# A change to a kernel

A Trainium2 kernel in raw Bass. Each change is traced through the code before it is run; then its result is given, and at the end why.

## The inputs

From the reference program:

~~~python
D_MODEL = 2048
BATCH = 1
SEQ = 256
DEPTH = 2
EPS = 1e-6
LRU_HEADS = 12
LRU_HEAD_DIM = 128
LRU_WIDTH = LRU_HEADS * LRU_HEAD_DIM
CONV_WIDTH = 4
LRU_C = 8.0
DIL_PATTERNS = ((128, 1), (512, 4), (2048, 16))
N_DIL = 3
ATT_HEADS_PER_GROUP = 4
ATT_HEAD_DIM = 128
ATT_HEADS = N_DIL * ATT_HEADS_PER_GROUP
ATT_WIDTH = ATT_HEADS * ATT_HEAD_DIM
ATT_OUT = ATT_HEADS_PER_GROUP * ATT_HEAD_DIM
EVEN_SIZES = (LRU_WIDTH, LRU_WIDTH, ATT_WIDTH, ATT_WIDTH, ATT_WIDTH, ATT_OUT)
EVEN_IN = 2 * LRU_WIDTH + 3 * ATT_WIDTH + ATT_OUT
EVEN_OUT = LRU_WIDTH + ATT_OUT
GLA_HEADS = 4
GLA_DK = 128
GLA_DV = 256
GLA_KW = GLA_HEADS * GLA_DK
GLA_VW = GLA_HEADS * GLA_DV
GLA_RANK = 16
GLA_TAU = 16.0
GLA_CHUNK = 64
SG_GROUPS = 4
SG_GROUP_DIM = 256
SG_WIDTH = SG_GROUPS * SG_GROUP_DIM
SG_CHUNK = 128
ODD_SIZES = (GLA_KW, GLA_KW, GLA_VW, GLA_RANK, GLA_VW, SG_WIDTH, SG_WIDTH, SG_WIDTH)
ODD_IN = 2 * GLA_KW + 2 * GLA_VW + GLA_RANK + 3 * SG_WIDTH
ODD_OUT = GLA_VW + SG_WIDTH
def setup_inputs(seed=0):
    out = dict(first_inputs(seed))
    for name, value in second_inputs(seed + 1).items():
        if name != "x":
            out[name + "_2"] = value
    return out
def setup_inputs(seed=0):
    import zlib
    import numpy as np
    out = dict(_drawn_inputs(seed))
    spreads = {}
    factors = {'hgrn_norm_g_2': 8.0, 'gdn_norm_g_2': 8.0, 'nsa_cmp_pos_2': 6.089}
    for name, (base, spread) in spreads.items():
        noise = np.random.default_rng([zlib.crc32(name.encode()), seed]).standard_normal(out[name].shape)
        drawn = base * np.exp(spread * noise) if base else spread * noise
        out[name] = __import__('jax').numpy.asarray(drawn.astype(out[name].dtype))
    for name, factor in factors.items():
        out[name] = (out[name] * factor).astype(out[name].dtype)
    return out
~~~

## The kernel

This version passes the check below. Parts that the changes do not touch are left out, as marked.

~~~python
from contextlib import ExitStack
import numpy as np
import concourse.bass as bass
from concourse import mybir
F32 = mybir.dt.float32
F32R = mybir.dt.float32r
I32 = mybir.dt.int32
ALU = mybir.AluOpType
ACT = mybir.ActivationFunctionType
AX = mybir.AxisListType
MUL, ADD, SUB, MAX, MIN = ALU.mult, ALU.add, ALU.subtract, ALU.max, ALU.min
D = 2048
EPS = 1e-6
SQ = 128.0 ** -0.5
NRAW = 3
# ... lines 16 to 22 stand in the diff
C_ID = 0
C_ZERO = 128
# ... lines 25 to 34 left out
COL_AT = {}
# ... lines 36 to 71 left out
def bc(ap, shape):
    return ap.to_broadcast(shape)
# ... lines 74 to 142 left out
        self.sq = sb("sq", [128, 512])
        self.rb = sb("rb", [128, 256])
        self.banks = [ctx.enter_context(nc.psum_tensor(f"ps{i}", [128, 512], F32))[:, :] for i in range(8)]
        self.ident = self.cst[:, C_ID:C_ID + 128]
        self.tri = self.cst[:, C_TRI:C_TRI + 128]
        self.one = self.cst[:, C_ONE:C_ONE + 128]
# ... lines 149 to 163 left out
        at, _ = COL_AT[name]
        return self.col[:, at + i:at + i + n]
    def lev(self, level):
        return self.cst[:, C_LEV + level * 128:C_LEV + (level + 1) * 128]
    def cell(self, n, *key):
        if key not in self.cells:
            self.cells[key] = self.st_n
            self.st_n += n
            assert self.st_n <= 768
        at = self.cells[key]
        return self.st[:, at:at + n]
# ... lines 175 to 181 left out
        self.l1_gb = sb("gb", [128, 4, 256])
# ... lines 183 to 196 left out
        self.l2_gd = sb("gd", [128, 2, 1024])
        self.l2_ee = sb("e", [128, 2, 1024])
        self.l2_at = sb("at", [128, 1024])
        self.l2_ac = sb("ac", [128, 512])
        self.l2_hn = sb("hn", [128, 1024])
# ... lines 202 to 208 left out
        at = [0]
        def take(n):
            o = at[0]
            at[0] += n
            assert at[0] <= 20864, at
            return ar[:, o:o + n]
        self.l3_gn = take(256)
        self.l3_sm = take(128)[:, 0:96].rearrange("p (a n) -> p a n", a=2)
        oall = take(4096)
        self.l3_o = [oall[:, i * 1024:(i + 1) * 1024].rearrange("p (a n) -> p a n", a=2) for i in range(4)]
# ... lines 219 to 221 left out
        self.l3_vb = take(1024).rearrange("p (a n) -> p a n", a=2)
        self.l3_kb = take(1024)
        self.l3_dt = take(1536)
        self.l3_lt = take(1536)
        self.l3_at = take(1536)
        self.l3_tm = take(1024)
        self.l3_tt = take(1024)
# ... lines 229 to 232 left out
        at[0] = base
        self.l3_k, e1, e2, self.l3_ha = (take(1024) for _ in range(4))
        self.l3_hc = take(512)
        self.l3_e = [e1, e2, take(1024)]
        at[0] = base + 8704
        qfv = [zm[:, 0:3072], take(3072)]
        self.l3_q, self.l3_f = ([qfv[g][:, i * 1024:(i + 1) * 1024] for g in range(2)] for i in range(2))
        self.l3_v = [qfv[g][:, 2048:3072].rearrange("p (a n) -> p a n", a=2) for g in range(2)]
        self.l3_m = zm.rearrange("p (a n) -> p a n", a=2)
        self.l3_ho = self.l3_k.rearrange("p (a n) -> p a n", a=2)
# ... lines 243 to 252 left out
        self.l4_kw = sb("kw", [128, 4, 256])
# ... lines 254 to 276 left out
        self.rate = (1, 1)
# ... lines 278 to 280 left out
    def wait_ge(self, *event):
        if event not in self.k.value:
            assert not self.k.counted, event
            return
        name, n = self.k.value[event]
        if self.seen.get(name, 0) < n:
            self.seen[name] = n
            self.e.wait_ge(self.k.sem(name), n)
    def up(self, name, *key, frees=()):
        self.last = self.k.add(name, 1, key)
        for b in frees:
            self.k.value["free", b.i, b.n] = self.last
        return self.k.sem(self.last[0]), 1
# ... lines 294 to 304 left out
    def bank(self, *key):
        return self.k.banks[key]
    def bg(self, gen, rate=(1, 1)):
        self.bgs.append(gen)
        self.rate = rate
# ... lines 310 to 338 left out
    def proj(self, n_tiles):
        for _ in range(2 * n_tiles):
            self.ahead()
            self.used += 1
            self.tick()
# ... lines 344 to 376 left out
        for i, (tt, n0, n1) in enumerate(((0, 0, 2), (0, 2, 4), (1, 0, 2), (1, 2, 3), (1, 3, 4))):
# ... lines 378 to 385 left out
        self.e.tensor_tensor(m.cell(n, "rs", *key), m.cell(n, "var", *key), m.cst[:, C_HALF:C_HALF + n],
                             ALU.pow).then_inc(*self.up("rstd", *key))
# ... lines 388 to 391 left out
    def headnorm(self, nh, tag):
        for tt in range(2):
            self.rsqrt(nh, tag, tt)
# ... lines 395 to 411 left out
        for tt in range(2):
# ... lines 413 to 418 left out
        L4 = m.l3_lt.rearrange("p (h b t) -> p h b t", h=4, b=3)
# ... lines 420 to 470 left out
class Scalar(Lane):
# ... lines 472 to 490 left out
        acc = m.cell(8, "ss", norm)[:, 4 * tt + nb:4 * tt + nb + 1]
# ... lines 492 to 502 left out
        for tt in range(2):
# ... lines 504 to 509 left out
        for nb in range(4):
# ... lines 511 to 533 left out
        for _ in range(6):
# ... lines 535 to 550 left out
        for nb in range(4):
# ... lines 552 to 563 left out
    def boundary(self, tag, part, nbs, src, root, norm=None, name=None):
        sq = lambda nb, tt: self.square(root, tt, nb, src[:, tt, nb * 512:(nb + 1) * 512], "out", tag, part, nb, tt)
        self.ahead()
        self.feed()
        for nb in nbs:
# ... lines 569 to 571 left out
        for nb in nbs[:-1]:
# ... lines 573 to 584 left out
    def turn(self, tag, c0, nch, read):
        m, e = self.m, self.e
        for c in range(0, nch, 2):
            self.wait_ge("turn", tag, c)
            self.wait_ge(*read(c))
            b = self.bank("turn", tag, c)
            e.activation(m.xhi[:, c0 + c:c0 + c + 2, :], halves(b.t), ACT.Copy).then_inc(*self.up("turn_hi", tag, c))
            yield
    def to_lhs(self, tag, src, c, n, *events):
        m = self.m
# ... lines 595 to 606 stand in the diff
            self.proj(len(ks))
            ns = slice(nb * 512, (nb + 1) * 512)
            for tt in range(2):
                xs = (m.x if dst is None else dst)[:, tt, ns]
                if dst is not None and first:
                    self.wait_ge("acc", tag, part, nb)
                    b = self.bank("acc", tag, part, nb, tt)
                    e.activation(xs, b.t, ACT.Copy).then_inc(*self.up("evicted", tag, nb, tt, frees=[b]))
                if last:
                    self.square(norm, tt, nb, xs, "out", tag, part, nb, tt)
    def headnorm(self, tag, o, nh, dv, sq, *events):
        n = nh * dv
        for tt in range(2):
            for event in events:
                self.wait_ge(*event)
            out = sq[tt] if isinstance(sq, list) else sq[:, tt * n:(tt + 1) * n]
            self.e.activation(out, o[:, tt, :], ACT.Square).then_inc(*self.up("hn_sq", tag, tt))
            yield
# ... lines 625 to 638 stand in the diff
                        b = self.bank("da_mm", tag, 8, g)
# ... lines 640 to 645 stand in the diff
                yield
                self.wait_ge("da_o", tag, tt, g)
                b = self.bank("da_o", tag, tt, g)
                e.activation(o[:, tt, g * dv:(g + per) * dv], b.t, ACT.Copy).then_inc(
                    *self.up("da_out", tag, tt, g, frees=[b]))
    def ln_set(self):
        self.e.preload_act_table_set(LNEXP)
# ... lines 653 to 663 left out
        for nb in range(3):
# ... lines 665 to 670 left out
        e.activation(s1, s1, ACT.Exp, scale=-1.0).then_inc(*self.up("lam_exp"))
# ... lines 672 to 675 left out
        self.rate = R1[1]
        self.sigmoids(1, m.l1_gb, "l1_gb")
        for nb in range(3):
# ... lines 679 to 685 left out
        for nb in range(6):
# ... lines 687 to 698 left out
        for nb in range(n):
# ... lines 700 to 785 left out
        for nb in range(2):
# ... lines 787 to 796 left out
        self.rate = (1, 1)
# ... lines 798 to 807 left out
    def tokens(self, tag, dst, last=False):
        for nb in range(2):
# ... lines 810 to 819 left out
        o, Ac = m.l2_ee, m.l2_ac
# ... lines 821 to 833 left out
        for tt in range(2):
# ... lines 835 to 847 left out
        e.activation(ab, ab, ACT.Exp, scale=-1.0).then_inc(*self.up("gla_exp"))
# ... lines 849 to 858 left out
        for tt in range(2):
# ... lines 860 to 864 left out
        for tt in range(2):
            self.wait_ge("evicted", "l2_vd", 1, 1)
            e.activation(m.l2_vd[:, tt, :], m.l2_vd[:, tt, :], ACT.Gelu_apprx_tanh).then_inc(*self.up("l2_gelu_v", tt))
        for tt in range(2):
# ... lines 869 to 881 left out
        for tt in range(2):
            self.wait_ge("evicted", "l2_u", 1, 1)
            e.activation(m.l2_u[:, tt, :], m.l2_u[:, tt, :], ACT.Gelu_apprx_tanh).then_inc(*self.up("l2_gelu_u", tt))
        for tt in range(2):
# ... lines 886 to 888 left out
        for tt in range(2):
# ... lines 890 to 892 left out
    def layer3(self):
# ... lines 894 to 897 left out
        for H in range(2):
# ... lines 899 to 909 left out
            self.bg(self.gdn(H), R3[0] if H == 0 else (1, 1))
            if H:
# ... lines 912 to 936 stand in the diff
        self.ends("l3")
# ... lines 938 to 941 left out
    def block_tokens(self, dst, tag, nb, z=None):
        self.proj(4)
        while z is not None and ("z", z) not in self.f:
            self.step()
        self.wait_ge("scale_x2")
# ... lines 947 to 953 stand in the diff
            dst = m.l3_qk[:, 4 * part:4 * part + 4, :] if part < 2 else m.l3_vt
            for c0 in (0, 2):
                for ch in (c0, c0 + 1):
# ... lines 957 to 961 left out
                    e.activation(dst[:, ch, :], m.l3_z[:, part * 4 + ch, 0:256], ACT.Copy,
                                 scale=m.c("gdn_conv", part * 8 + H * 4 + ch)).then_inc(*self.up("conv0", H, part, ch))
# ... lines 964 to 967 left out
    def gdn(self, H):
        m, e = self.m, self.e
        qk, sm, DT, AT, Tm, U = m.l3_qk, m.l3_sm, m.l3_dt, m.l3_at, m.l3_tm, m.l3_mx
        if H:
            yield from self.conv(1)
        for part in range(3):
            self.wait_ge("conv", H, part, 3, 3)
# ... lines 975 to 984 stand in the diff
            self.wait_ge("small_T")
            b = self.bank("small_T")
            e.activation(bsv, b.t[:, 0:128].rearrange("p (a n) -> p a n", a=2)[:, :, 0:16], ACT.Copy).then_inc(
                *self.up("small", 0, frees=[b]))
            self.sq_turned = ("small_T",)
            self.ln_set()
# ... lines 991 to 1009 stand in the diff
                dst = DT[:, (g % 3) * 512:(g % 3) * 512 + 512]
# ... lines 1011 to 1052 left out
        e.activation(U[:, 512:1024], b.t, ACT.Copy).then_inc(*self.up("gd_u", H, 1, frees=[b]))
        self.f.add("mid")
        yield
        for tt in range(2):
# ... lines 1057 to 1067 stand in the diff
        yield
        self.ln_set()
        self.wait_ge("hg", g, "floor")
# ... lines 1071 to 1083 stand in the diff
            self.proj(4)
            if tag == "l4_vs":
                self.wait_all("f0")
                self.wait_ge("rstd", "x4")
# ... lines 1088 to 1108 left out
        self.rate = R4[1]
# ... lines 1110 to 1178 left out
        for tt in range(2):
# ... lines 1180 to 1191 left out
        for half, blocks in enumerate((range(0, 6), range(6, 11))):
# ... lines 1193 to 1234 left out
class Vector(Lane):
# ... lines 1236 to 1242 left out
    def mean_root(self, n, scale, *key):
        m = self.m
        self.wait_ge("sum", *key)
        self.e.tensor_scalar(m.cell(n, "var", *key), m.cell(n, "sum", *key), scale, EPS, MUL, ADD).then_inc(
            *self.up("var", *key))
# ... lines 1248 to 1250 left out
        self.e.tensor_reduce(m.cell(2, "sum", norm), m.cell(8, "ss", norm).rearrange("p (a n) -> p a n", a=2), AX.X,
                             ADD).then_inc(*self.up("sum", norm))
# ... lines 1253 to 1265 left out
        for tt in range(2):
# ... lines 1267 to 1315 left out
        for _ in range(6):
# ... lines 1317 to 1338 left out
        e.tensor_tensor(s, r, m.cell(2, "rs", "x2"), MUL).then_inc(*self.up("scale_x2"))
# ... lines 1340 to 1370 left out
        self.e.tensor_reduce(m.cell(1, "sum", norm, tt), m.cell(8, "ss", norm)[:, 4 * tt:4 * tt + 4], AX.X, ADD).then_inc(
            *self.up("sum", norm, tt))
        self.mean_root(1, 1.0 / D, norm, tt)
    def boundary(self, tag, part, nbs, src, root, gpost, loaded, out, norm=None, name=None):
        self.ahead()
        self.feed()
        for nb in nbs:
            self.add(src, tag, part, nb, 0, "acc0")
        for nb in nbs[:-1]:
            self.gain(src, nb, 0, root, gpost, loaded)
        self.root(root, 0)
        for nb in nbs[:-1]:
# ... lines 1383 to 1407 left out
        for nb in nbs:
# ... lines 1409 to 1412 left out
        for nb, tt in ((2, 1), (3, 0), (3, 1)):
            self.post(src, root, out, nb, tt)
        self.used += 4
    def evict(self, out, tag, nb, q, scale=None):
        m = self.m
        self.wait_ge("acc", tag, nb)
        b = self.bank("acc", tag, nb, q)
        o = out if len(out.shape) == 3 else halves(out)
        r = bc(m.rb[:, :].unsqueeze(1), [128, 2, 256])
        if scale is None:
            t = self.e.tensor_tensor(o, halves(b.t), r, MUL)
        else:
            t = self.e.scalar_tensor_tensor(out=o, in0=halves(b.t), scalar=scale, in1=r, op0=MUL, op1=MUL)
        t.then_inc(*self.up("scaled", tag, nb, q, frees=[b]))
# ... lines 1427 to 1430 left out
    def turn(self, tag, c0, nch):
        m = self.m
        for c in range(0, nch, 2):
            self.wait_ge("turn_hi", tag, c)
            b = self.bank("turn", tag, c)
            s = slice(c0 + c, c0 + c + 2)
            self.e.tensor_tensor(m.xlo[:, s, :], halves(b.t), m.xhi[:, s, :].bitcast(F32), SUB).then_inc(
                *self.up("turn_lo", tag, c, frees=[b]))
            yield
# ... lines 1440 to 1444 left out
    def add(self, dst, tag, part, nb, tt, event="acc"):
# ... lines 1446 to 1449 left out
    def out_part(self, tag, part, ks, dst=None, last=False, first=True, norm=None, gpost=None, loaded=None, held=False):
        for nb in range(2 if held else 4):
# ... lines 1452 to 1469 left out
        self.e.scalar_tensor_tensor(out=xs, in0=src[:, tt, ns], scalar=m.cell(1, "rs", norm, tt), in1=xs, op0=MUL,
                                    op1=ADD).then_inc(*self.up("x_post", tag, nb, tt))
    def headnorm(self, tag, o, nh, dv, gb, gate, sq, *events):
        m, e = self.m, self.e
        n = nh * dv
        for tt in range(2):
            s = sq[tt] if isinstance(sq, list) else sq[:, tt * n:(tt + 1) * n]
            self.wait_ge("hn_sq", tag, tt)
            e.tensor_reduce(m.cell(nh, "sum", tag, tt), s.rearrange("p (h e) -> p h e", h=nh), AX.X, ADD).then_inc(
                *self.up("sum", tag, tt))
            self.mean_root(nh, 1.0 / dv, tag, tt)
            yield
        for tt in range(2):
            r = m.cell(nh, "rs", tag, tt)
            oo = o[:, tt, :].rearrange("p (h e) -> p h e", h=nh)
            self.wait_ge("rstd", tag, tt)
            e.tensor_tensor(oo, oo, bc(r.unsqueeze(2), [128, nh, dv]), MUL).then_inc(*self.up("hn", tag, tt, 0))
            if tag == "gla":
                yield
            self.wait_ge("hn", tag, tt, 0)
            for event in events:
                self.wait_ge(*event)
            g = gb if gb.shape[1] == n else bc(gb.unsqueeze(1), [128, nh, dv])
            w = o[:, tt, :] if gb.shape[1] == n else oo
            e.tensor_tensor(w, w, g, MUL).then_inc(*self.up("hn", tag, tt, 1))
            yield
# ... lines 1496 to 1501 stand in the diff
        for event in events:
            self.wait_ge(*event)
        e.memset(At[:, 0:nI * 128], 0.0).then_inc(*self.up("da_zero", tag))
        for now in skew(9, 4):
            for s, it in now:
# ... lines 1507 to 1509 left out
                if s == 0 and it > 1:
                    B, w = r3(b), nh * 256 // (2 * h)
# ... lines 1512 to 1521 left out
                if s == 3 and it == 0:
                    self.wait_ge("da_zero", tag)
                    for g in range(nI // 4):
                        self.wait_ge("da_mm", tag, it, 4 * g)
                        bk = self.bank("da_mm", tag, it, 4 * g)
                        e.copy_predicated(At[:, g * 512:(g + 1) * 512].rearrange("p (i t) -> p i t", i=4),
# ... lines 1528 to 1534 stand in the diff
                    n = 64 // h
                    split = lambda ap: ap.rearrange("p (i m n) -> p i m n", i=nI, n=h)
                    e.copy_predicated(At[:, 0:nI * 128].rearrange("p (i m n) -> p i m n", i=nI, n=2 * h)[:, :, :, h:2 * h],
# ... lines 1538 to 1544 stand in the diff
        gain = lambda c: m.c("ev_norm", c)
# ... lines 1546 to 1558 left out
        for nb in range(3):
# ... lines 1560 to 1575 left out
        self.rate = R1[1]
        self.silu_blocks(1, m.l1_gb, "l1_gb")
        for nb in range(3):
            self.proj(4)
        self.finish()
        for tag, dst, scale in (("l1_q", m.l1_r, SQ), ("l1_k", m.l1_i, None)):
# ... lines 1582 to 1598 left out
        for nb in range(n):
# ... lines 1600 to 1704 left out
        for tag, dst, scale in (("l2_q", m.l2_q, SQ), ("l2_k", m.l2_k, None)):
# ... lines 1706 to 1718 left out
        self.rate = (1, 1)
        for nb in range(4):
# ... lines 1721 to 1733 left out
        b, At, q, k = m.l2_b[:, :], m.l2_at[:, :], m.l2_q[:, :], m.l2_k[:, :]
# ... lines 1735 to 1741 left out
        B = pairs(b, 64)
# ... lines 1743 to 1786 left out
        b, at = m.l2_b, m.l2_at
# ... lines 1788 to 1816 left out
        vd, vt, W, u, gd = m.l2_vd, m.l2_vt, m.l2_w, m.l2_u, m.l2_gd
# ... lines 1818 to 1820 left out
        for tt in range(2):
# ... lines 1822 to 1831 left out
        for tt in range(2):
            z = vd[:, tt, :].rearrange("p (g e) -> p g e", g=4)
            self.wait_ge("gate_sq", tt)
            e.tensor_reduce(m.cell(4, "sum", "gate", tt), vt[:, tt, :].rearrange("p (g e) -> p g e", g=4), AX.X,
                            ADD).then_inc(*self.up("sum", "gate", tt))
# ... lines 1837 to 1839 left out
            e.tensor_tensor(z, z, bc(m.cell(4, "rs", "gate", tt).unsqueeze(2), [128, 4, 256]), MUL).then_inc(
                *self.up("gate_v", tt, 0))
# ... lines 1842 to 1869 left out
    def layer3(self):
# ... lines 1871 to 1882 left out
        for H in range(2):
# ... lines 1884 to 1903 left out
            self.bg(self.gdn(H), R3[0] if H == 0 else (1, 1))
            if H:
# ... lines 1906 to 1916 stand in the diff
                        self.wait_ge("conv", 1, i, 3, 3)
# ... lines 1918 to 1936 stand in the diff
        self.bg(self.entry_post("x3", "l3", "norm02"))
        self.ends("l3")
    def conv(self, H, parts=(0, 1, 2)):
        m, e = self.m, self.e
        for part in parts:
            dst = m.l3_qk[:, 4 * part:4 * part + 4, :] if part < 2 else m.l3_vt
            for c0 in (0, 2):
                for j in range(1, 4):
                    for ch in (c0, c0 + 1):
# ... lines 1946 to 1950 left out
                        e.scalar_tensor_tensor(out=d, in0=m.l3_z[:, part * 4 + ch, j:j + 256],
                                               scalar=m.c("gdn_conv", j * 24 + part * 8 + H * 4 + ch), in1=d, op0=MUL,
                                               op1=ADD).then_inc(*self.up("conv", H, part, ch, j))
                    if j == 2:
                        yield
# ... lines 1956 to 1961 stand in the diff
        Tm, Tt = m.l3_tm, m.l3_tt
# ... lines 1963 to 1967 left out
        if H == 0:
            bsv, ld, sp = sm[:, :, 32:48], sm[:, :, 0:8], sm[:, :, 16:24]
            be = sm[:, :, 8:16]
            self.wait_ge("small", 2)
            e.tensor_scalar(be, be, 1.0, None, ADD).then_inc(*self.up("small_v", "one"))
            self.wait_ge("small_v", "one")
            e.reciprocal(be, be).then_inc(*self.up("small_v", "beta"))
            e.tensor_tensor(ld, bsv[:, :, 0:8], bc(m.c("dt_bias", 0, 8).unsqueeze(1), [128, 2, 8]), ADD).then_inc(
                *self.up("small_v", "dt"))
# ... lines 1977 to 1989 stand in the diff
            bk = self.bank("gd_vT", H, hh)
            self.wait_ge("gd_vT", H, hh)
            for i in range(2):
                for tt in range(2):
                    h = hh + i
# ... lines 1995 to 2000 stand in the diff
                    x2 = qk[:, 2 * g:2 * g + 2, :].rearrange("p c n -> p (c n)")
                    self.wait_ge("gd_root", H, g)
                    e.scalar_tensor_tensor(out=x2, in0=x2, scalar=SQ if g < 2 else 1.0,
                                           in1=DT[:, (g % 3) * 512:(g % 3) * 512 + 512], op0=MUL, op1=MUL).then_inc(
# ... lines 2005 to 2032 left out
        for bi in (0, 2):
            e.tensor_tensor(d4[:, :, bi, :], d4[:, :, bi, :], bc(m.tri.unsqueeze(1), [128, 4, 128]), MUL).then_inc(
                *self.up("gd_tri", H, bi))
        self.wait_ge("gd_tri", H, 2)
        for now in skew(8, 2):
            for s, i in now:
                if s == 1:
                    h, w = i % 4, i // 4
                    bk = self.bank("gd_prods", H, i)
# ... lines 2042 to 2057 stand in the diff
            yield
            w = 1 << level
            if level < 6:
# ... lines 2061 to 2064 left out
                e.tensor_tensor(first(Tm, w), first(Tm, w), packed(b.t, w), SUB).then_inc(
# ... lines 2066 to 2068 left out
            e.tensor_tensor(later(Tt, w), later(Tt, w), packed(b.t, w), SUB).then_inc(*self.up("gd_tt", H, level, frees=[b]))
# ... lines 2070 to 2072 left out
        self.wait_ge("gd_lu", H)
        e.tensor_tensor(vb[:, 1, :], vb[:, 1, :], bk.t, SUB).then_inc(*self.up("gd_v1", H, frees=[bk]))
# ... lines 2075 to 2091 stand in the diff
        for h in range(4):
            s = slice(h * 256, (h + 1) * 256)
            hh = g * 4 + h
            e.tensor_scalar(f[:, s], f[:, s], oml[:, hh:hh + 1], lb[:, hh:hh + 1], MUL, ADD).then_inc(
                *self.up("hg", g, "f", h))
        yield
        self.wait_ge("hg", g, "f", 3)
        self.wait_ge("end", "act", before)
        self.wait_ge("end", "pe", before)
        e.tensor_scalar(K, f, -1.0, 1.0, MUL, ADD).then_inc(*self.up("hg", g, "k"))
        e.tensor_scalar(At, f, 2.0 ** -63, None, MAX).then_inc(*self.up("hg", g, "floor"))
        self.wait_ge("scaled", "l3_q", g, 1)
        e.tensor_tensor(later(m.l3_e[0], 1), later(m.l3_q[g], 1), later(f, 1), MUL).then_inc(*self.up("da_mul", tag, 1))
        yield
        self.wait_ge("hg_ln", g)
        self.wait_ge("da_mul", tag, 1)
        self.wait_ge("hg", g, "k")
        for h in range(4):
            s = slice(h * 256, (h + 1) * 256)
            e.tensor_tensor_scan(f[:, s], At[:, s], At[:, s], 0.0, ADD, ALU.bypass).then_inc(*self.up("hg", g, "cum", h))
# ... lines 2112 to 2122 stand in the diff
        for i, (tag, dst) in enumerate((("l4_kc", m.l4_kc), ("l4_vc", m.l4_vc), ("l4_ks", m.l4_ks), ("l4_kw", m.l4_kw))):
            self.proj(4)
# ... lines 2125 to 2278 left out
class Tensor(Lane):
# ... lines 2280 to 2283 left out
    def take(self, ring, *key):
        i = self.turns[ring] % 4 + (0 if ring == "acc" else 4)
        self.turns[ring] += 1
        b = Bank(i, self.uses[i], self.m.banks[i])
        self.uses[i] += 1
        self.k.banks[key] = b
        if b.n:
            self.wait_ge("free", i, b.n - 1)
        return b
    def mm(self, out, l, r, start=True, stop=True):
        return self.e.matmul(out, l, r, start=start, stop=stop, skip_group_check=True)
# ... lines 2295 to 2407 left out
        def turn(piece):
            if piece == 2:
                self.entry_tile(norm, tag, 0, (2, 3))
            if piece == 3:
                self.entry_tile(norm, tag, 1, range(4))
# ... lines 2413 to 2466 left out
    def turn(self, tag, src, nch, *event):
        m = self.m
        for c in range(0, nch, 2):
            b = self.take("ps", "turn", tag, c)
            self.wait_ge(*event)
            for i in range(2):
                for tt in range(2):
                    t = self.e.transpose(b.t[:, i * 256 + tt * 128:i * 256 + tt * 128 + 128],
                                         src[:, tt, (c + i) * 128:(c + i + 1) * 128], m.ident)
            t.then_inc(*self.up("turn", tag, c))
            yield
# ... lines 2478 to 2493 left out
    def decay_attention(self, tag, q, k, v, nh, dv, E, At, Ac, v_in, *events):
        nI = nh * 2
        for now in skew(9, 4):
            for s, it in now:
# ... lines 2498 to 2506 left out
                if 0 < it < 8:
# ... lines 2508 to 2511 left out
                    t.then_inc(*self.up("da_mm", tag, it, 0))
                    continue
                for g in range(0, nI if it < 8 else nh, 4):
# ... lines 2515 to 2517 left out
                        t = self.mm(bk.t[:, i * 128:(i + 1) * 128], inst(l, x), inst(r, y), start=i == 0)
# ... lines 2519 to 2524 stand in the diff
        for tt in range(2):
            for g in range(0, nh, per):
                bk = self.take("ps", "da_o", tag, tt, g)
# ... lines 2528 to 2535 left out
    def layer1(self):
# ... lines 2537 to 2542 left out
        block = lambda tag, nb, i, mode: self.project((tag, nb), "ev_in", range(i * 4, i * 4 + 4), mode, x)
# ... lines 2544 to 2720 left out
    def layer3(self):
        m = self.m
        x = self.normed("x2")
        block = lambda tag, nb, i, mode: self.project((tag, nb), "ab_in", range(i * 4, i * 4 + 4), mode, x)
        for H in range(2):
# ... lines 2726 to 2734 left out
            self.bg(self.gdn(H), R3[0] if H == 0 else (1, 1))
            if H:
# ... lines 2737 to 2762 stand in the diff
        self.ends("l3")
# ... lines 2764 to 2770 left out
    def gdn(self, H):
        m, tr = self.m, self.e.transpose
        qk, sm, LT, AT, kb, vb, Mx, Tm, Tt = (m.l3_qk, m.l3_sm, m.l3_lt, m.l3_at, m.l3_kb, m.l3_vb, m.l3_mx, m.l3_tm,
                                              m.l3_tt)
        hs = lambda h: slice(h * 128, (h + 1) * 128)
# ... lines 2776 to 2779 left out
        yield
# ... lines 2781 to 2792 stand in the diff
            for i in range(2):
                for tt in range(2):
# ... lines 2795 to 2800 stand in the diff
                if s == 1:
                    bk = self.take("ps", "gd_ss", H, g)
                    self.wait_ge("gd_sq", H, g)
                    self.mm(bk.t, m.one, m.l3_dt[:, (g % 3) * 512:(g % 3) * 512 + 512]).then_inc(*self.up("gd_ss", H, g))
# ... lines 2805 to 2899 left out
    def hgrn(self, g):
        m = self.m
        for i in range(3):
            yield
        yield from self.decay_attention(f"hg{g}", m.l3_q[g], m.l3_k, m.l3_v[g], 4, 128, m.l3_e, m.l3_ha, m.l3_hc,
                                        ("evicted", "l3_v", g, 1), ("scaled", "l3_q", g, 1), ("hg", g, "cum", 3))
        yield
# ... lines 2907 to 2912 stand in the diff
        block = lambda tag, nb, i, mode, head=None: self.project((tag, nb), "nsa_in", range(i * 4, i * 4 + 4), mode, x,
# ... lines 2914 to 3046 left out
def schedule():
# ... lines 3048 to 3051 left out
    def blocks(name, bs):
        for b in bs:
            tiles(name, range(4 * b, 4 * b + 4))
    def small(name, n):
# ... lines 3056 to 3060 left out
    for part in ("1", "2", "3", "f0", "4", "f1"):
# ... lines 3062 to 3064 left out
        if part == "2":
            blocks("od_in", [0, 1])
            small("od_alr", 16)
            blocks("od_in", [2, 3, 8, 9, 4, 5, 6, 7, 10, 11])
            outs("od_out", [[0, 1], [2, 3]])
# ... lines 3070 to 3076 stand in the diff
            small("nsa_small", 48)
            blocks("nsa_in", [0, 1, 2, 3])
# ... lines 3079 to 3086 left out
def build(nc, a, out):
    with ExitStack() as ctx:
# ... lines 3089 to 3095 left out
        block = ctx.enter_context(nc.Block())
# ... lines 3097 to 3171 left out
~~~

## The check

Each version is built for the chip and then run in the instruction-level simulator with its race detector on. The run must end, and the outputs must be finite and agree with the reference within bounds. A version can fail by a data race, a semaphore race, a deadlock, NaN or inf, wrong values, a read of memory that it has not written, or a refusal by the build. The simulator fills memory that was never written with NaN and refuses most reads of bytes that still belong to an earlier tile.

## Change 1, to the kernel above

~~~diff
--- before.py
+++ after.py
@@ -16,7 +16,7 @@
 NSPLIT = 5
 R1 = ((1, 2), (1, 1), (1, 1))
 R4 = ((7, 5), (4, 3))
-R3 = ((5, 3), (4, 3), (6, 5))
+R3 = ((5, 3), (7, 4), (1, 1), (6, 5))
 TILE = 2048
 HALF = 1024
 LNEXP = "natural_log_exp_and_others"
@@ -595,12 +595,12 @@
         for event in events:
             self.wait_ge(*event)
         self.e.activation(m.xhi[:, c:c + n, :], src, ACT.Copy).then_inc(*self.up("lhs_hi", tag, c))
-    def evict(self, out, tag, nb, q, scale=None):
+    def evict(self, out, tag, nb, q, scale=None, func=ACT.Copy):
         self.wait_ge("acc", tag, nb)
         b = self.bank("acc", tag, nb, q)
         src = halves(b.t) if len(out.shape) == 3 else b.t
         kw = {} if scale is None else {"scale": scale}
-        self.e.activation(out, src, ACT.Copy, **kw).then_inc(*self.up("evicted", tag, nb, q, frees=[b]))
+        self.e.activation(out, src, func, **kw).then_inc(*self.up("evicted", tag, nb, q, frees=[b]))
     def out_part(self, tag, part, ks, dst=None, last=False, first=True, norm=None, held=False):
         m, e = self.m, self.e
         for nb in range(2 if held else 4):
@@ -625,14 +625,26 @@
         for tt in range(2):
             yield
             yield
-    def decay_attention(self, tag, o, nh, dv, E, Ac):
+    def decay_attention(self, tag, o, nh, dv, E, At, Ac):
         e = self.e
+        At3 = At.rearrange("p (i t) -> p i t", t=128)
         for now in skew(9, 4):
             for s, it in now:
                 if s == 0 and it > 1:
                     X = E[(it - 1) % 3]
                     self.wait_ge("da_diff", tag, it)
                     e.activation(X, X, ACT.Exp).then_inc(*self.up("da_exp", tag, it))
+                if s == 3 and it in (6, 7):
+                    self.wait_ge("da_mm", tag, it, 0)
+                    self.wait_ge("da_put", tag, it - 1, 0)
+                    b = self.bank("da_mm", tag, it, 0)
+                    src = b.t.rearrange("p (i t) -> p i t", t=64)
+                    h = 1 << (it - 1)
+                    for j in range(64 // h):
+                        ps = slice(2 * h * j, 2 * h * j + h)
+                        up = self.up("da_put", tag, it, 0, frees=[b]) if j == 64 // h - 1 else self.up("da_part", tag)
+                        e.activation(At3[ps, :, 2 * h * j + h:2 * h * j + 2 * h], src[ps, :, j * h:(j + 1) * h],
+                                     ACT.Copy).then_inc(*up)
                 if s == 3 and it == 8:
                     for g in range(nh // 4):
                         self.wait_ge("da_mm", tag, 8, g)
@@ -640,6 +652,8 @@
                         e.activation(Ac[:, g * 512:(g + 1) * 512], b.t, ACT.Copy).then_inc(
                             *self.up("da_cross", tag, g, frees=[b]))
             yield
+        yield
+        yield
         per = 512 // dv
         for tt in range(2):
             for g in range(0, nh, per):
@@ -912,25 +926,26 @@
                 self.f -= {("z", part) for part in range(3)}
         for g in range(2):
             if g:
+                self.block_tokens(m.l3_o[1], "l3_g", 1)
                 while "mid" not in self.f:
                     self.step()
+                self.rate = R3[2]
                 self.wait_ge("gd_o", 1, 1)
             self.block_rows(0 if g == 0 else None)
+            if g == 0:
+                self.rate = R3[1]
             self.block_rows(1 if g == 0 else None)
-            self.rate = R3[1]
             self.block_tokens(m.l3_v[g], "l3_v", g, 2 if g == 0 else None)
-            self.block_tokens(m.l3_o[g], "l3_g", g)
             if g == 0:
+                self.block_tokens(m.l3_o[0], "l3_g", 0)
                 self.bg(self.hgrn(0), R3[1])
         self.finish()
         for g in (2, 3, 0):
-            for _ in self.turn(f"l3_o{g}", 4 * g, 4, lambda c: ("acc", "l3_g", 1)):
+            for _ in self.turn(f"l3_o{g}", 4 * g, 4, lambda c: ("acc", "l3_v", 1)):
                 pass
-        self.bg(self.hgrn(1), R3[2])
+        self.bg(self.hgrn(1), R3[3])
         self.out_part("ab_out", 0, [2, 3, 0], dst=m.l3_m)
         self.finish()
-        for _ in self.turn("l3_o1", 4, 4, lambda c: ("acc", "l3_g", 1)):
-            pass
         self.out_part("ab_out", 1, [1], dst=m.l3_m, last=True, first=False, norm="m3", held=True)
         self.boundary("ab_out", 1, (2, 3), m.l3_m, "m3", "x3", "norm02")
         self.bg(self.entry_post("x3", "l3", "norm02"))
@@ -947,7 +962,8 @@
         for tt in range(2):
             if z is not None:
                 self.wait_ge("conv", 1, z, 3, 3)
-            self.evict(dst[:, tt, :], tag, nb, tt, self.m.cell(2, "scale_x2")[:, tt:tt + 1])
+            self.evict(dst[:, tt, :], tag, nb, tt, self.m.cell(2, "scale_x2")[:, tt:tt + 1],
+                       ACT.Silu if tag == "l3_g" else ACT.Copy)
     def conv(self, H, parts=(0, 1, 2)):
         m, e = self.m, self.e
         for part in parts:
@@ -975,10 +991,6 @@
         e.activation(qk, qk, ACT.Silu).then_inc(*self.up("gd_silu", H, 0))
         yield
         e.activation(m.l3_vt, m.l3_vt, ACT.Silu).then_inc(*self.up("gd_silu", H, 1))
-        o = m.l3_o[2 + H]
-        for tt in range(2):
-            self.wait_ge("evicted", "l3_g", 2 + H, 1)
-            e.activation(o[:, tt, :], o[:, tt, :], ACT.Silu).then_inc(*self.up("gd_gate", H, tt))
         yield
         if H == 0:
             bsv = sm[:, :, 32:48]
@@ -991,19 +1003,21 @@
             e.activation(m.cell(8, "ea"), m.c("a_log", 0, 8), ACT.Exp).then_inc(*self.up("small", 1))
             self.wait_ge("small", 0)
             e.activation(sm[:, :, 8:16], bsv[:, :, 8:16], ACT.Exp, scale=-1.0).then_inc(*self.up("small", 2))
+            yield
             self.wait_ge("small_v", "abs")
             e.activation(sm[:, :, 16:24], sm[:, :, 16:24], ACT.Exp, scale=-1.0).then_inc(*self.up("small", 3))
             self.wait_ge("small", 3)
             e.activation(sm[:, :, 16:24], sm[:, :, 16:24], ACT.Ln, bias=1.0).then_inc(*self.up("small", 4))
-            yield
+        else:
+            self.ln_set()
+        for hh in range(0, 4, 2):
+            yield
+        if H == 0:
             yield
             self.wait_ge("small_sum")
             b = self.bank("small_sum")
             e.activation(sm[:, :, 24:32], b.t[:, 0:16].rearrange("p (a n) -> p a n", a=2), ACT.Copy).then_inc(
                 *self.up("small", 5, frees=[b]))
-        else:
-            self.ln_set()
-        for hh in range(0, 4, 2):
             yield
         for now in skew(4, 3):
             for s, g in now:
@@ -1057,11 +1071,11 @@
             self.wait_ge("gd_o", H, tt)
             b = self.bank("gd_o", H, tt)
             e.activation(m.l3_vb[:, tt, :], b.t, ACT.Copy).then_inc(*self.up("gd_out", H, tt, frees=[b]))
-        yield from self.headnorm(f"gd{H}", m.l3_vb, 4, 128, DT, ("gd_out", H, 1), ("l_gn",))
+        yield from self.headnorm(f"gd{H}", m.l3_vb, 4, 128, DT, ("gd_out", H, 1))
         self.ends(f"gd{H}")
     def hgrn(self, g):
         m, e = self.m, self.e
-        f, At, o = m.l3_f[g], m.l3_ha, m.l3_o[g]
+        f, At = m.l3_f[g], m.l3_ha
         before = "gd1" if g == 0 else "hg0"
         self.wait_ge("scaled", "l3_f", g, 1)
         e.activation(f, f, ACT.Sigmoid).then_inc(*self.up("hg_sig", g))
@@ -1071,13 +1085,12 @@
         e.activation(At, At, ACT.Ln).then_inc(*self.up("hg_ln", g))
         yield
         yield
-        yield from self.decay_attention(f"hg{g}", m.l3_ho, 4, 128, m.l3_e, m.l3_hc)
-        for tt in range(2):
-            self.wait_ge("evicted", "l3_g", g, 1)
-            e.activation(o[:, tt, :], o[:, tt, :], ACT.Silu).then_inc(*self.up("hg_gate", g, tt))
-        yield
-        yield from self.headnorm(f"hg{g}", m.l3_ho, 4, 128, m.l3_e[0], ("da_out", f"hg{g}", 1, 0), ("l_gn",))
+        yield from self.decay_attention(f"hg{g}", m.l3_ho, 4, 128, m.l3_e, At, m.l3_hc)
+        yield
+        yield from self.headnorm(f"hg{g}", m.l3_ho, 4, 128, m.l3_e[0], ("da_out", f"hg{g}", 1, 0))
         self.ends(f"hg{g}")
+        if g:
+            yield from self.turn("l3_o1", 4, 4, lambda c: ("acc", "l3_v", 1))
     def layer4(self):
         m, e = self.m, self.e
         for tag, dst in (("l4_vs", m.l4_vs), ("l4_vw", m.l4_vw)):
@@ -1496,6 +1509,31 @@
             self.wait_ge("hn", tag, tt, 1)
             e.tensor_tensor(o[:, tt, :], o[:, tt, :], gate[:, tt, :], MUL).then_inc(*self.up("hn", tag, tt, 2))
             yield
+    def gated_norm(self, tag, o, gb, n, sq):
+        m, e = self.m, self.e
+        gate = m.l3_o[n]
+        self.wait_ge("evicted", "l3_g", n, 1)
+        self.wait_ge("l_gn")
+        for tt in range(2):
+            g4 = gate[:, tt, :].rearrange("p (h e) -> p h e", h=4)
+            e.tensor_tensor(g4, g4, bc(gb.unsqueeze(1), [128, 4, 128]), MUL).then_inc(*self.up("hn", tag, tt))
+        for tt in range(2):
+            self.wait_ge("hn_sq", tag, tt)
+            e.tensor_reduce(m.cell(4, "sum", tag, tt), sq[:, tt * 512:(tt + 1) * 512].rearrange("p (h e) -> p h e", h=4),
+                            AX.X, ADD).then_inc(*self.up("sum", tag, tt))
+            self.mean_root(4, 1.0 / 128, tag, tt)
+            yield
+        for tt in range(2):
+            r = m.cell(4, "rs", tag, tt)
+            self.wait_ge("rstd", tag, tt)
+            self.wait_ge("hn", tag, tt)
+            for h in range(4):
+                hs = slice(h * 128, (h + 1) * 128)
+                t = e.scalar_tensor_tensor(out=gate[:, tt, hs], in0=o[:, tt, hs], scalar=r[:, h:h + 1], in1=gate[:, tt, hs],
+                                           op0=MUL, op1=MUL)
+            t.then_inc(*self.up("l3_o", n, tt))
+            yield
+            yield
     def decay_attention(self, tag, q, k, b, nh, E, At, *events):
         m, e = self.m, self.e
         nI = nh * 2
@@ -1528,7 +1566,7 @@
                                           bc(m.ident.bitcast(I32).unsqueeze(1), [128, 4, 128]),
                                           bk.t.rearrange("p (i t) -> p i t", i=4)).then_inc(
                             *self.up("da_put", tag, it, g, frees=[bk]))
-                if s == 3 and 0 < it < 8:
+                if s == 3 and 0 < it < 6:
                     self.wait_ge("da_mm", tag, it, 0)
                     self.wait_ge("da_put", tag, it - 1, 1 if it == 1 else 0)
                     bk = self.bank("da_mm", tag, it, 0)
@@ -1538,7 +1576,7 @@
                                       bc(later(m.lev(it - 1), h).bitcast(I32).unsqueeze(1), [128, nI, n, h]),
                                       split(bk.t)).then_inc(*self.up("da_put", tag, it, 0, frees=[bk]))
             yield
-        for tt in range(2):
+        for i in range(4):
             yield
     def layer1(self):
         m, e = self.m, self.e
@@ -1906,11 +1944,13 @@
                 self.f -= {("z", part) for part in range(3)}
         for g in range(2):
             if g:
+                self.proj(4)
                 while "mid" not in self.f:
                     self.step()
-            for i in range(4):
+                self.rate = R3[2]
+            for i in range(3):
                 self.proj(4)
-                while g == 0 and i < 3 and ("z", i) not in self.f:
+                while g == 0 and ("z", i) not in self.f:
                     self.step()
                 if i < 2:
                     if g == 0:
@@ -1918,19 +1958,18 @@
                     for q in range(2):
                         dst = (m.l3_q, m.l3_f)[i][g]
                         self.evict(dst[:, q * 512:(q + 1) * 512], ("l3_q", "l3_f")[i], g, q)
-                if i == 1:
+                if (g, i) == (0, 0):
                     self.rate = R3[1]
             if g == 0:
+                self.proj(4)
                 self.bg(self.hgrn(0), R3[1])
         self.finish()
         for g in (2, 3, 0):
             for _ in self.turn(f"l3_o{g}", 4 * g, 4):
                 pass
-        self.bg(self.hgrn(1), R3[2])
+        self.bg(self.hgrn(1), R3[3])
         self.out_part("ab_out", 0, [2, 3, 0], dst=m.l3_m)
         self.finish()
-        for _ in self.turn("l3_o1", 4, 4):
-            pass
         self.out_part("ab_out", 1, [1], dst=m.l3_m, last=True, first=False, norm="m3", gpost=m.l3_gpost, loaded="l_gbc3",
                       held=True)
         self.boundary("ab_out", 1, (2, 3), m.l3_m, "m3", m.l3_gpost, "l_gbc3", "l3", "x3", "norm02")
@@ -1956,6 +1995,15 @@
                 if c0:
                     self.f.add(("z", part))
                 yield
+    def start_inverse(self, H, tt):
+        m, e = self.m, self.e
+        L4 = m.l3_lt.rearrange("p (h b t) -> p h b t", h=4, b=3)
+        T = m.l3_tt.rearrange("p (h a t) -> p h a t", h=4, a=2)[:, :, tt, :]
+        self.wait_ge("gd_prod", H, 3)
+        e.tensor_tensor(T, L4[:, :, tt * 2, :], bc(m.lev(0).unsqueeze(1), [128, 4, 128]), MUL).then_inc(
+            *self.up("gd_t0", H, tt, 0))
+        self.wait_ge("gd_t0", H, tt, 0)
+        e.tensor_tensor(T, bc(m.ident.unsqueeze(1), [128, 4, 128]), T, SUB).then_inc(*self.up("gd_t0", H, tt, 1))
     def gdn(self, H):
         m, e = self.m, self.e
         qk, sm, DT, LT, AT, kb, vb, Mx = m.l3_qk, m.l3_sm, m.l3_dt, m.l3_lt, m.l3_at, m.l3_kb, m.l3_vb, m.l3_mx
@@ -1977,13 +2025,6 @@
             self.wait_ge("small_v", "dt")
             e.scalar_tensor_tensor(out=sp, in0=ld, scalar=-1.0, in1=ld, op0=MUL, op1=MAX).then_inc(*self.up("small_v", "abs"))
             yield
-            self.wait_ge("small", 4)
-            e.scalar_tensor_tensor(out=ld, in0=ld, scalar=0.0, in1=sp, op0=MAX, op1=ADD).then_inc(*self.up("small_v", "sp"))
-            self.wait_ge("small_v", "sp")
-            e.tensor_tensor(ld, ld, bc(m.cell(8, "ea").unsqueeze(1), [128, 2, 8]), MUL).then_inc(*self.up("small_v", "mul"))
-            self.wait_ge("small_v", "mul")
-            e.tensor_scalar(ld, ld, -1.0, None, MUL).then_inc(*self.up("small_v", "ld"))
-            yield
         self.wait_ge("small_v", "beta")
         for hh in range(0, 4, 2):
             yield
@@ -1995,6 +2036,15 @@
                     e.tensor_scalar(vb[:, tt, h * 128:(h + 1) * 128], bk.t[:, (i * 2 + tt) * 128:(i * 2 + tt + 1) * 128],
                                     sm[:, tt, 8 + hd + h:9 + hd + h], None, MUL).then_inc(
                         *self.up("gd_vb", H, h, tt, frees=[bk] if i and tt else ()))
+        if H == 0:
+            self.wait_ge("small", 4)
+            e.scalar_tensor_tensor(out=ld, in0=ld, scalar=0.0, in1=sp, op0=MAX, op1=ADD).then_inc(*self.up("small_v", "sp"))
+            self.wait_ge("small_v", "sp")
+            e.tensor_tensor(ld, ld, bc(m.cell(8, "ea").unsqueeze(1), [128, 2, 8]), MUL).then_inc(*self.up("small_v", "mul"))
+            self.wait_ge("small_v", "mul")
+            e.tensor_scalar(ld, ld, -1.0, None, MUL).then_inc(*self.up("small_v", "ld"))
+            yield
+            yield
         for now in skew(4, 3):
             for s, g in now:
                 if s == 2:
@@ -2042,16 +2092,9 @@
                     self.wait_ge("gd_prods", H, i)
                     e.tensor_tensor((LT if w == 0 else AT)[:, h * 384:h * 384 + 384], bk.t[:, 0:384],
                                     DT[:, h * 384:h * 384 + 384], MUL).then_inc(*self.up("gd_prod", H, i, frees=[bk]))
-            yield
-        L4 = LT.rearrange("p (h b t) -> p h b t", h=4, b=3)
-        v4 = lambda ap, tt: ap.rearrange("p (h a t) -> p h a t", h=4, a=2)[:, :, tt, :]
-        self.wait_ge("gd_prod", H, 3)
-        for tt in range(2):
-            e.tensor_tensor(v4(Tt, tt), L4[:, :, tt * 2, :], bc(m.lev(0).unsqueeze(1), [128, 4, 128]), MUL).then_inc(
-                *self.up("gd_t0", H, tt, 0))
-            self.wait_ge("gd_t0", H, tt, 0)
-            e.tensor_tensor(v4(Tt, tt), bc(m.ident.unsqueeze(1), [128, 4, 128]), v4(Tt, tt), SUB).then_inc(
-                *self.up("gd_t0", H, tt, 1))
+                    if i in (4, 6):
+                        self.start_inverse(H, (i - 4) // 2)
+            yield
         yield
         for level in range(1, 7):
             yield
@@ -2075,17 +2118,13 @@
         yield
         self.f.add("mid")
         yield
-        o = m.l3_o[2 + H]
-        yield from self.headnorm(f"gd{H}", vb, 4, 128, m.l3_gn[:, 128:256], o, DT, ("l_gn",))
-        for tt in range(2):
-            self.wait_ge("hn", f"gd{H}", tt, 2)
-            e.tensor_copy(o[:, tt, :], vb[:, tt, :]).then_inc(*self.up("l3_o", 2 + H, tt))
+        yield from self.gated_norm(f"gd{H}", vb, m.l3_gn[:, 128:256], 2 + H, DT)
         self.ends(f"gd{H}")
     def hgrn(self, g):
         m, e = self.m, self.e
         f, At, K = m.l3_f[g], m.l3_ha, m.l3_k
         lb, oml = m.cell(8, "lb_b"), m.cell(8, "lb_o")
-        tag, o, oo = f"hg{g}", m.l3_o[g], m.l3_ho
+        tag = f"hg{g}"
         before = "gd1" if g == 0 else "hg0"
         self.wait_ge("hg_sig", g)
         self.wait_ge("lb", 4)
@@ -2112,11 +2151,10 @@
         yield
         yield from self.decay_attention(tag, m.l3_q[g], K, f, 4, m.l3_e, At, ("hg", g, "cum", 3), ("scaled", "l3_q", g, 1))
         yield
-        yield from self.headnorm(tag, oo, 4, 128, m.l3_gn[:, 0:128], o, m.l3_e[0], ("l_gn",))
-        for tt in range(2):
-            self.wait_ge("hn", tag, tt, 2)
-            e.tensor_copy(o[:, tt, :], oo[:, tt, :]).then_inc(*self.up("l3_o", g, tt))
+        yield from self.gated_norm(tag, m.l3_ho, m.l3_gn[:, 0:128], g, m.l3_e[0])
         self.ends(tag)
+        if g:
+            yield from self.turn("l3_o1", 4, 4)
     def layer4(self):
         m, e = self.m, self.e
         self.proj(4)
@@ -2519,6 +2557,8 @@
                     t.then_inc(*self.up("da_mm", tag, it, g))
             yield
         per = 512 // dv
+        yield
+        yield
         self.wait_ge("da_put", tag, 7, 0)
         self.wait_ge("da_cross", tag, nh // 4 - 1)
         self.wait_ge(*v_in)
@@ -2737,26 +2777,27 @@
                 self.f -= {("z", part) for part in range(3)}
         for g in range(2):
             if g:
+                block("l3_g", 1, 7, "A")
                 while "mid" not in self.f:
                     self.step()
-            for i, (tag, at, mode) in enumerate((("l3_q", 0, "B"), ("l3_f", 2, "B"), ("l3_v", 4, "A"), ("l3_g", 6, "A"))):
+                self.rate = R3[2]
+            for i, (tag, at, mode) in enumerate((("l3_q", 0, "B"), ("l3_f", 2, "B"), ("l3_v", 4, "A"))):
                 block(tag, g, at + g, mode)
                 while g == 0 and i < 3 and ("z", i) not in self.f:
                     self.step()
-                if i == 1:
+                if (g, i) == (0, 0):
                     self.rate = R3[1]
             if g == 0:
+                block("l3_g", 0, 6, "A")
                 self.bg(self.hgrn(0), R3[1])
         self.finish()
         for g in (2, 3, 0):
             for _ in self.turn(f"l3_o{g}", m.l3_o[g], 4, "l3_o", g, 1):
                 pass
-        self.bg(self.hgrn(1), R3[2])
+        self.bg(self.hgrn(1), R3[3])
         lhs = lambda k: ("turn_lo", f"l3_o{k // 4}", 2)
         self.out_part("ab_out", 0, "ab_out", [2, 3, 0], lhs)
         self.finish()
-        for _ in self.turn("l3_o1", m.l3_o[1], 4, "l3_o", 1, 1):
-            pass
         self.out_part("ab_out", 1, "ab_out", [1], lhs, held=True)
         self.entry_tile("x3", "l3", 0, (0, 1))
         self.bg(self.entry_post("x3", "l3"))
@@ -2781,12 +2822,6 @@
         if H == 0:
             self.small_first(16, "small_T", "scaled", "l3_small", 0, 0)
             yield
-            bk = self.take("ps", "small_sum")
-            self.wait_ge("small_v", "ld")
-            self.mm(bk.t[:, 0:8], m.tri, sm[:, 0, 0:8])
-            self.mm(bk.t[:, 8:16], m.one, sm[:, 0, 0:8], start=False)
-            self.mm(bk.t[:, 8:16], m.tri, sm[:, 1, 0:8], start=False).then_inc(*self.up("small_sum"))
-            yield
         for hh in range(0, 4, 2):
             bk = self.take("ps", "gd_vT", H, hh)
             self.wait_ge("gd_silu", H, 1)
@@ -2795,6 +2830,14 @@
                     t = tr(bk.t[:, (i * 2 + tt) * 128:(i * 2 + tt + 1) * 128],
                            m.l3_vt[:, hh + i, tt * 128:(tt + 1) * 128], m.ident)
             t.then_inc(*self.up("gd_vT", H, hh))
+            yield
+        if H == 0:
+            yield
+            bk = self.take("ps", "small_sum")
+            self.wait_ge("small_v", "ld")
+            self.mm(bk.t[:, 0:8], m.tri, sm[:, 0, 0:8])
+            self.mm(bk.t[:, 8:16], m.one, sm[:, 0, 0:8], start=False)
+            self.mm(bk.t[:, 8:16], m.tri, sm[:, 1, 0:8], start=False).then_inc(*self.up("small_sum"))
             yield
         for now in skew(4, 3):
             for s, g in now:
@@ -2907,6 +2950,8 @@
         for i in range(6):
             yield
         self.ends(f"hg{g}")
+        if g:
+            yield from self.turn("l3_o1", m.l3_o[1], 4, "l3_o", 1, 1)
     def layer4(self):
         m = self.m
         x = self.normed("x4")
@@ -3070,7 +3115,7 @@
         if part == "3":
             blocks("ab_in", [8, 10, 12, 14])
             small("ab_small", 16)
-            blocks("ab_in", [9, 11, 13, 15, 0, 2, 4, 6, 1, 3, 5, 7])
+            blocks("ab_in", [9, 11, 13, 15, 0, 2, 4, 6, 7, 1, 3, 5])
             outs("ab_out", [[2, 3, 0], [1]])
         if part == "4":
             blocks("nsa_in", [7, 4, 5, 6, 8, 9])
~~~

### Trace

1. Hunks in order.
 - `R3` grows to four rates.
 - Scalar `evict` gains `func`.
 - Scalar `decay_attention` gains `At`, and copies the `da_mm` banks of it 6 and 7 into `At`. Two yields are added.
 - Scalar `layer3`: `l3_g` block 1 moves before "mid", and the turn of `l3_o1` moves into `hgrn(1)`.
 - `block_tokens` uses Silu for `l3_g`.
 - The in-place Silu passes `gd_gate` and `hg_gate` disappear.
 - The later small steps (Vector's sp, mul and ld, Tensor's `small_sum` and Scalar's copy of it) are moved behind the `gd_vT` turns.
 - Vector: `gated_norm` replaces `headnorm` plus `tensor_copy`, the predicated put stops at it 5, and `start_inverse` goes inside the product loop.
 - Tensor: the order of blocks changes, with two yields before `da_o`.
 - `schedule`: `ab_in` order becomes `..., 0, 2, 4, 6, 7, 1, 3, 5`.

2. Does the weight stream match its consumer? For g=0 Tensor projects blocks 0, 2, 4, then `block("l3_g", 0, 6, "A")`. For g=1 it projects `block("l3_g", 1, 7, "A")`, then 1, 3, 5. The stream is 0,2,4,6,7,1,3,5, which is equal. Scalar consumes l3_g 1 first in g=1, and Vector calls `self.proj(4)` there. Each lane makes four block steps per g.

3. Are the rates alike in the lanes? `R3[1]` is set after the first block of g=0 in all lanes. `R3[2]` follows "mid" in all three, and `R3[3]` goes with `hgrn(1)`. The interleaving agrees.

4. Scalar copies, it=6: h=32, 64//h=2. j=0 takes partitions 0:32, columns 32:64 from source columns 0:32. j=1 takes partitions 64:96, columns 96:128 from 32:64. It=7: h=64, partitions 0:64, columns 64:128 from 0:64. The bank holds 512 = 8 x 64 columns, `At` holds 1024 = 8 x 128. Starts are 0 and 64, and ScalarE reads PSUM and writes SBUF legally. Is dropping the mask correct? The old destination is `[..., h:2 * h]` of every block of 2h with source `n=h`. The level mask selects the first-half keys of that same block, if levels mean pairs of halves. The new rectangles are exactly those. The contents of `lev` are left out.

5. Order on `At`: Scalar waits `("da_put", tag, it - 1, 0)`, so it=6 follows Vector's put of it 5 and, through it, the earlier puts and `da_zero`. It=7 waits Scalar's own put of 6. Tensor waits `("da_put", tag, 7, 0)` before `da_o`. The j=0 copy of it=6 increments `da_part`, which nobody waits on. The later copy's completion covers it, since the Trainium skill's PSUM page calls ScalarE's queue strict FIFO. The bank is freed only by the last copy, and for it=7 there is one copy.

6. Does `da_put` now have two producers whose counts mix? Vector makes it 0 (g=0,1) and it 1 to 5, seven increments per tag. Scalar makes two. `up` calls `self.k.add(name, 1, key)` and then takes the semaphore by `self.k.sem(self.last[0])`. If the counter is by name alone and the lanes are counted one after another, Vector's hg0 and hg1 give 1 to 14 and Scalar's four give 15 to 18. Tensor would then wait for 16 when only 9 arrive before `da_o` of hg0, which would hang. If `add` keeps a counter per issuing engine, the counts are Vector 5 -> 7 and Scalar 6 -> 1, and all waits are exact. The printed naming ("small" against "small_v", "evicted" against "scaled") never shows one name in two engines. `add` is left out, and its return of a semaphore name of its own permits either. This stays open.

7. Would a stage wait close a cycle? Scalar at stage 3 of it 6 is in tick 9. Stage 0 of it 8, its last Exp, is in tick 8, so no Exp stands behind the new wait. Vector's put of it 5 needs `da_mm` 5, whose Exp was issued earlier. No cycle.

8. The other caller of Scalar `decay_attention`: the signature has a new positional `At`. The layer-2 code is left out, and shows only `o, Ac = m.l2_ee, m.l2_ac` followed by its own `tt` loops. If it called the helper, the missing argument would stop the build. Vector's layer-2 code has its own `B = pairs(b, 64)`, which points to a separate routine. Not decided by printed lines.

9. Silu at eviction: `block_tokens` writes `l3_o[n]` with Silu and signals `evicted`. The removed waits had the same buffer. `gated_norm` waits `("evicted", "l3_g", n, 1)` and `l_gn` before multiplying by the gain. Copy evictions keep scale, and ACTIVATE applies scale before the function, so Silu(scale·x·...) equals the old order. A set switch after `ln_set` is loaded by the back end, per the Trainium skill's ScalarE page, and Silu passes already stood between `ln_set` calls.

10. `gated_norm`: sums come from `hn_sq` buffers, 512 columns per tt, as before. The result is gate·gain·o·rstd, the same product. The `hn` waits order gain against the fused multiply. The increment on the fourth head follows three disjoint writes on an in-order engine. `l3_o[n]` is the turn's source, and Tensor waits `("l3_o", n, 1)`. The removed `tensor_copy` has no remaining wait of its own.

11. Turn of `l3_o1` in the background: it writes `xhi`/`xlo` chunks 4 to 7. Concurrent `out_part` 0 reads ks 2, 3, 0, chunks 8 to 15 and 0 to 3. These are disjoint. The old reader is covered by `("acc", "l3_v", 1)`, now the last projection. `out_part` 1 comes after `finish()` and uses `turn_lo` of `l3_o1`.

12. Small steps: Vector issues "abs" before the vT work. Scalar runs small 3 and 4 on it, then Vector runs sp, mul, ld after both vT turns. Tensor waits `small_v ld` after taking both vT banks, which Vector frees without needing small 4. Scalar's copy of `small_sum` stands after small 4. "ea" is small 1, earlier than small 4. No cycle.

13. `start_inverse`: called at i=4 and 6. It waits `gd_prod H 3`, the last write of `LT` (w=0 is i 0 to 3). It writes halves tt=0 and tt=1 of `l3_tt`, a region apart from `l3_lt` and `l3_at`. Later `AT` products do not touch either. In both calls the second step waits on `gd_t0` 0. For H=1 the previous `Tt` readers precede `gd_prods` 1 on Tensor's queue, and Vector has waited on that. This closes.

14. Weighing: values, buffers, banks and stream order close. The riskiest new access is Scalar's write into `At` after Vector's puts, closed by `self.wait_ge("da_put", tag, it - 1, 0)`. The remaining doubt is the shared name `da_put`, which would hang if semaphores are counted by name alone, with the layer-2 call second. Neither is shown as a fault by printed lines, so the forecast is a pass, with a deadlock next.

Verdict before the run: it passes the check (chance of passing: 64 in 100).

### Result

The version deadlocked.

~~~text
DeadlockException: Deadlock detected!
simulate(): machine quiescent with 11 timeline(s) still parked — deadlock:
  Core 0: DVE waits for ACT, ACT waits for PE, PE waits for DVE.
  Core 0: DVE is stuck at I-26184 (CopyPredicated, kernel.py:1805): da_put (Sem140) is 2 and must be >= 5. ACT I-22098 (Activation, kernel.py:646) would add 1, but comes 614 instructions after I-21068, where ACT is stuck; 19 more instructions would add to it.
  Core 0: ACT is stuck at I-21068 (Activation, kernel.py:846): da_mm (Sem108) is 4 and must be >= 5. PE I-4576 (Matmult, kernel.py:2332) would add 1, but comes 4 instructions after I-4572, where PE is stuck; 20 more instructions would add to it.
  Core 0: PE is stuck at I-4572 (EventSemaphore, just before kernel.py:2332): gla_mul (Sem164) is 2 and must be >= 3. DVE I-26196 (TensorTensor, kernel.py:1818) would add 1, but comes 7 instructions after I-26184, where DVE is stuck.
  Core 0: PL is stuck at I-29995 (TensorTensor, kernel.py:386): var (Sem151) is 2 and must be >= 3. DVE I-26242 (TensorScalarPtr, ke
~~~

## Trying a fix

Step 6 found it: `da_put` has two producers in one count. Scalar's four layer-3 puts likely take 1 to 4, so DVE's first `da_put` becomes 5; Sem140 stands at 2 and DVE waits for 5. PE (`gla_mul`) and ACT (`da_mm`) park behind. Scalar's puts need `da_part`.

~~~diff
--- before.py
+++ after.py
@@ -637,5 +637,5 @@
                 if s == 3 and it in (6, 7):
                     self.wait_ge("da_mm", tag, it, 0)
-                    self.wait_ge("da_put", tag, it - 1, 0)
+                    self.wait_ge(*(("da_put", tag, 5, 0) if it == 6 else ("da_part", tag, 6, 1)))
                     b = self.bank("da_mm", tag, it, 0)
                     src = b.t.rearrange("p (i t) -> p i t", t=64)
@@ -643,5 +643,5 @@
                     for j in range(64 // h):
                         ps = slice(2 * h * j, 2 * h * j + h)
-                        up = self.up("da_put", tag, it, 0, frees=[b]) if j == 64 // h - 1 else self.up("da_part", tag)
+                        up = self.up("da_part", tag, it, j, frees=[b] if j == 64 // h - 1 else ())
                         e.activation(At3[ps, :, 2 * h * j + h:2 * h * j + 2 * h], src[ps, :, j * h:(j + 1) * h],
                                      ACT.Copy).then_inc(*up)
@@ -2560,5 +2560,5 @@
         yield
         yield
-        self.wait_ge("da_put", tag, 7, 0)
+        self.wait_ge("da_part", tag, 7, 0)
         self.wait_ge("da_cross", tag, nh // 4 - 1)
         self.wait_ge(*v_in)
~~~

`da_put` is again raised by Vector alone and `da_part` by Scalar alone, three times per tag. Tensor's wait for Scalar's last put reaches Vector's puts through Scalar's wait on put 5. No semaphore is added. A left-out wait on `da_put` 6 or 7 would stop the build, and a fault in the reordered layer 3 may have been hidden; a pass is still likelier. Chance of passing: 80 in 100.

The patched version passed the check.

The pass confirms that separating Scalar's puts from `da_put` cures the fault; the patched version was not run on a chip. It does not show how the left-out `add` counts, or that Scalar's puts took 1 to 4, which the try rightly called likely. Nothing of the change is given up: Scalar still makes the last two puts and the order is the one intended. Renaming Vector's puts and their waits would do as well.

## Why change 1 failed

The deciding rule is that one name is one count, numbered in the order in which the lanes are written and not in run order. It rests on `self.k.add(name, 1, key)`, which is given no engine, on `self.k.sem(name)` in `wait_ge`, and on the message. Before the change these waits were exact because Vector alone raised the name. A chip would hang too: the waits are in the program, and the Trainium skill's page on debugging hangs names unsatisfiable semaphore waits as a cause.

The trace in hindsight. Step 6 found the place and wrote the right alternative, "If the counter is by name alone", then left it open; step 14 turned it into a pass because it was not "shown as a fault by printed lines". The printed lines point to it, though the body of `add` is left out: `self.k.add(name, 1, key)` is given no engine. The step's own remark that no printed name has two engines pointed the same way.

Step 6 also guessed Vector first (1 to 14, then Scalar 15 to 18) and a hang in hg0. The message fits Scalar first, with the stall already in layer 2. The step's count also left out Vector's layer-2 puts under the same name, which the message shows, so even with Vector first the hgrn puts would not start at 1.

Step 5 called the `da_put` waits enough for order, which holds only if step 6 closes. Step 14 leaned on the same wait when it called Scalar's write into `At` closed. Step 8's doubt, the layer-2 call, did not stop the build, and the patched version leaves that signature alone.

To carry over. When part of a job moves to another engine, check whether its increments reuse a semaphore name that the first engine still raises; where wait values are counted by name as the lanes are written, even an earlier layer's waits on that name shift.
